# A change to a kernel

A Trainium2 kernel in Tile for eight cores. Each change is traced through the code before it is run; then its result is given, and at the end why.

## The inputs

From the reference program:

~~~python
D_MODEL = 1024
BATCH = 1
SEQ = 2048
DEPTH = 1
DEC_BATCH = 1
DEC_SEQ = 256
PAST_LEN = 128
MIX_WIDTH = D_MODEL
FNET_WIDTH = D_MODEL // 2
FNET_GROUPS = 4
FNET_GROUP_DIM = FNET_WIDTH // FNET_GROUPS
RET_WIDTH = MIX_WIDTH - FNET_WIDTH
RET_HEADS = 4
RET_HEAD_DIM = RET_WIDTH // RET_HEADS
D_FF = 4 * D_MODEL
CHUNK = 128
ROPE_BASE = 10000.0
EPS = 1e-6
N_MOD = 6
IN_WIDTH = FNET_WIDTH + 4 * RET_WIDTH
SPLITS = (FNET_WIDTH, FNET_WIDTH + RET_WIDTH, FNET_WIDTH + 2 * RET_WIDTH, FNET_WIDTH + 3 * RET_WIDTH)
DECAY_OFFSET_FWD = 0.0
DECAY_OFFSET_BWD = 0.5
kernel_name = "hymba_fnet_retnet_adaln_encoder"
_drawn_inputs = setup_float32
def setup_float32(seed: int = 0) -> dict:
    key = jax.random.key(0)
    ks = jax.random.split(key, 16)
    f32 = jnp.float32
    nrm = lambda k, shape, s: jax.random.normal(k, shape, f32) * s
    return {
        "x_prompt": nrm(ks[0], (BATCH, SEQ, D_MODEL), 1.0),
        "x_sample": nrm(ks[1], (DEC_BATCH, DEC_SEQ, D_MODEL), 1.0),
        "c_prompt": nrm(ks[2], (BATCH, D_MODEL), 1.0),
        "c_sample": nrm(ks[3], (DEC_BATCH, D_MODEL), 1.0),
        "ada_w": nrm(ks[4], (DEPTH, D_MODEL, N_MOD * D_MODEL), 0.5 * D_MODEL ** -0.5),
        "ada_b": nrm(ks[5], (DEPTH, N_MOD * D_MODEL), 0.02),
        "norm_mix": 1.0 + nrm(ks[6], (DEPTH, D_MODEL), 0.02),
        "w_in": nrm(ks[7], (DEPTH, D_MODEL, IN_WIDTH), D_MODEL ** -0.5),
        "w_fnet": nrm(ks[8], (DEPTH, FNET_GROUPS, FNET_GROUP_DIM, FNET_GROUP_DIM), FNET_GROUP_DIM ** -0.5),
        "w_out": nrm(ks[9], (DEPTH, MIX_WIDTH, D_MODEL), MIX_WIDTH ** -0.5),
        "norm_mlp": 1.0 + nrm(ks[10], (DEPTH, D_MODEL), 0.02),
        "w_mlp_in": nrm(ks[11], (DEPTH, D_MODEL, D_FF), D_MODEL ** -0.5),
        "w_mlp_out": nrm(ks[12], (DEPTH, D_FF, D_MODEL), D_FF ** -0.5),
        "norm_final": 1.0 + nrm(ks[13], (D_MODEL,), 0.02),
    }
def setup_float32(seed=0):
    import zlib
    import numpy as np
    out = dict(_drawn_inputs(seed))
    spreads = {}
    factors = {'norm_mix': 8.0, 'norm_mlp': 6.355, 'norm_final': 2.75}
    for name, (base, spread) in spreads.items():
        noise = np.random.default_rng([zlib.crc32(name.encode()), seed]).standard_normal(out[name].shape)
        drawn = base * np.exp(spread * noise) if base else spread * noise
        out[name] = __import__('jax').numpy.asarray(drawn.astype(out[name].dtype))
    for name, factor in factors.items():
        out[name] = (out[name] * factor).astype(out[name].dtype)
    return out
def setup_inputs():
    return {k: jnp.asarray(v).astype(jnp.bfloat16) for k, v in setup_float32(0).items()}
~~~

## The kernel

This version passes the check below. Parts that the changes do not touch are left out, as marked.

~~~python
import math
import numpy as np
import ml_dtypes
import concourse.bass as bass
import concourse.tile as tile
from concourse import mybir
from concourse.libnrt import PhysicalAddress, get_dma_mask_from_physical, logical_to_physical_core_id
BF = mybir.dt.bfloat16
F32 = mybir.dt.float32
ACT = mybir.ActivationFunctionType
ALU = mybir.AluOpType
AX = mybir.AxisListType
SP_, SS_ = 2048, 256
D = 1024
EPS = 1e-6
GROUPS = [list(range(8))]
_AX8 = ("core_a", "core_b", "hbm")
def input_shard_spec():
    return {
        "x_sample": (None, _AX8, None),
    }
def _bf(a):
    return np.ascontiguousarray(np.asarray(a, np.float32)).astype(ml_dtypes.bfloat16)
def _tables():
    T = {}
# ... lines 26 to 47 left out
    def rot(pos):
        ang = pos[..., None] * inv
        c, s = np.cos(ang), np.sin(ang)
        return np.stack([np.concatenate([c, c], -1), np.concatenate([-s, s], -1)], -2)
# ... lines 52 to 81 left out
def kernel(tc, ins, outs):
    nc = tc.nc
    T = {k: nc.inline_tensor(v, name="tab_" + k) for k, v in _tables().items()}
    V, S, G, PE = nc.vector, nc.scalar, nc.gpsimd, nc.tensor
    MULT, ADD, SUB = ALU.mult, ALU.add, ALU.subtract
    DEP = mybir.DependencyInfo(mybir.DependencyClass.Sync, mybir.DependencyReason.DATA)
    SCHED = mybir.DependencyInfo(mybir.DependencyClass.NoSync, mybir.DependencyReason.SCHED_ONLY)
    triggers = []
    def exchange(pairs, stream, after=None, **pat):
        outs_ = [o for o, _ in pairs]
        with tc.collective(replica_groups=GROUPS, shared_outs=outs_, sems=1, stream=stream) as cc:
            (recv,) = cc.sems
            inc = 0
            for o, i in pairs:
                inc += cc.remote_dma_broadcast_einops(o, i, remote_sem=recv, **pat)
                if after is not None:
                    tc.add_manual_dep(cc.last_trigger.ins, after.ins.name, DEP)
                if triggers:
                    tc.add_manual_dep(cc.last_trigger.ins, triggers[-1].ins.name, SCHED)
                triggers.append(cc.last_trigger)
            cc.wait_inc(recv, inc, acquire=outs_)
    def route(arm, rank):
        mine = arm.logical % 8
        node = arm.node_id_4
        me = logical_to_physical_core_id(arm.logical, node)
        peer = logical_to_physical_core_id(arm.logical - mine + rank, node)
        pa = PhysicalAddress.from_phys(peer, node_id=node)
        return pa.pnc, pa.rid, get_dma_mask_from_physical(me, peer)
    def to_rank0(pairs, bufs):
        count = len(pairs(1))
        with tc.collective(replica_groups=GROUPS, shared_outs=bufs, sems=count, stream="out") as cc:
            for arm in tc.SwitchCoreId([mybir.EngineType.Pool], n=128):
                mine = arm.logical % 8
                if mine == 0:
                    cc.wait_entry_barrier(synchronizes=bufs)
                    inc = 0
                    for r in range(1, 8):
                        me = logical_to_physical_core_id(arm.logical, arm.node_id_4)
                        peer = logical_to_physical_core_id(arm.logical + r, arm.node_id_4)
                        inc += get_dma_mask_from_physical(peer, me).bit_count()
                    for recv, (o, _, whole) in zip(cc.sems, pairs(1)):
                        cc.wait_inc(recv, inc, acquire=[whole])
                else:
                    pnc, rid, mask = route(arm, 0)
                    for recv, (o, i, _) in zip(cc.sems, pairs(mine)):
                        cc.remote_dma(o, i, remote_sem=recv, pid=pnc, routing_id=rid, dma_engine_mask=mask)
    bulk = []
    def load(out, in_, after=None, lag=2):
        d = nc.sync.dma_start(out=out, in_=in_)
        if after is not None:
            tc.add_manual_dep(d.ins, after.ins.name, DEP)
        if len(bulk) >= lag:
            tc.add_manual_dep(d.ins, bulk[-lag].ins.name, DEP)
        bulk.append(d)
        return d
    ORD = {mybir.EngineType.PE, mybir.EngineType.DVE, mybir.EngineType.Activation, mybir.EngineType.SP}
    with (tc.sbuf_pool(name="A", bufs=1) as A, tc.psum_pool(name="ps", bufs=1) as PSP,
          tc.manual_schedule(engines=ORD)):
        def mm(shape=(128, 512), dt=F32):
            return PSP.tile(list(shape), dt, name="mm", tag="mm", bufs=5)
        def trp(shape):
            return PSP.tile(list(shape), BF, name="tr", tag="tr", bufs=2)
        def small(shape):
            return PSP.tile(list(shape), F32, name="sm", tag="sm", bufs=1)
        def sb(name, shape, dt=BF, tag=None, bufs=1):
            return A.tile(list(shape), dt, name=name, tag=tag or name, bufs=bufs)
        def ring(name, shape=(128, 8, 512)):
            return A.tile(list(shape), BF, name=name, tag="w", bufs=11)
        def sl(name):
            return T[name][bass.ds(pid, 1)].squeeze(0)
        adaw = ins["ada_w"][0].rearrange("(k p) n -> p k n", p=128)
        winv = ins["w_in"][0].rearrange("(k p) n -> p k n", p=128)
# ... lines 154 to 158 left out
        S.preload_act_table_set("silu_and_others")
        win = [None] * 5
        win[0] = ring("win0")
        S.dma_start(out=win[0][:, 0:8:4, :], in_=winv[:, 0:8:4, 0:512])
        S.dma_start(out=craw[0:8, :], in_=ins["c_prompt"][0].rearrange("(k p) -> k p", p=128))
        S.dma_start(out=craw[8:16, :], in_=ins["c_sample"][0].rearrange("(k p) -> k p", p=128))
        graw = sb("graw", (56, 128))
        graw2 = sb("graw2", (16, 128))
        pid = nc.sync.partition_id()
        G.memset(identb[:], 0.0)
        G.affine_select(out=identb[:], in_=identb[:], compare_op=ALU.not_equal, fill=1.0, base=0,
                        pattern=[[-1, 128]], channel_multiplier=1)
        nc.sync.dma_start(out=adaA[:], in_=adaw[:, :, bass.ds(pid * 256, 256)])
        nc.sync.dma_start(out=xp[:, 0, :], in_=ins["x_prompt"][0][bass.ds(pid * 128, 128), :])
        nc.sync.dma_start(out=xp[:, 1, :], in_=ins["x_prompt"][0][bass.ds(pid * -128 + 1920, 128), :])
        nc.sync.dma_start(out=graw[8:56, :], in_=ins["ada_b"][0].rearrange("(k p) -> k p", p=128))
        nc.sync.dma_start(out=graw[0:8, :], in_=ins["norm_mix"][0].rearrange("(k p) -> k p", p=128))
        nc.sync.dma_start(out=xsm[:], in_=ins["x_sample"][0])
        load(win[0][:, 1:8:4, :], winv[:, 1:8:4, 0:512])
        eps = sb("eps", (128, 1), F32)
        V.memset(eps[:], EPS)
        onesb = sb("onesb", (128, 512))
        V.memset(onesb[:], 1.0)
        cT = sb("cT", (128, 8, 2, 32))
        V.memset(cT[:], 0.0)
        ssq = sb("ssq", (128, 5), F32)
        V.memset(ssq[:], 1.0)
        def warm(n, tag="mm", bufs=5):
            pw = PSP.tile([128, 512], F32, name="pw", tag=tag, bufs=bufs)
            for _ in range(n):
                PE.matmul(pw[:], lhsT=onesb[:, 0:128], rhs=onesb[:], start=True, stop=True)
        warm(8)
        csil = sb("csil", (16, 128))
        junk = sb("junk", (128, 1024), tag="rsq", bufs=2)
# ... lines 193 to 196 left out
        V.tensor_copy(cT[:, :, :, 0], pc[:].rearrange("p (c k) -> p k c", c=2))
        def mods_mm(wt, n, nm):
            pm = small([128, n])
            for k in range(8):
                for q in range(4):
                    PE.matmul(pm[q * 32:(q + 1) * 32, :], lhsT=cT[:, k, q // 2, :],
                              rhs=wt[:, k, (q % 2) * n:(q % 2 + 1) * n],
                              start=(k == 0), stop=(k == 7), skip_group_check=True)
            mo = sb("mo" + nm, (128, n))
            last = (S.copy if nm == "B" else V.tensor_copy)(mo[:], pm[:])
            mg = sb("mg" + nm, (4, 8, n), tag="st" if nm == "A" else "adaA")
            exchange([(mg[:], mo[0:128:32, :])], "m" + nm, repeat="R q f -> S q R f")
            return mg, last
        def mods_t(mg, n, bT, nm, pool=None):
            z = n // 128
            pt = pool((128, 8, z, 4), BF) if pool else trp([128, 8, z, 4])
            for r in range(8):
                for i in range(z):
                    PE.transpose(pt[:, r, i, :], mg[:, r, i * 128:(i + 1) * 128], identb[0:4, 0:4])
            mt = sb("mt" + nm, (128, 16 * z, 2), F32)
            for c in range(2):
                V.tensor_tensor(mt[:, :, c].rearrange("p (r h i) -> p r h i", r=8, h=2),
                                pt[:, :, :, 2 * c:2 * c + 2].rearrange("p r i h -> p r h i"),
                                bT.rearrange("p (r h i) -> p r h i", r=8, h=2), ADD)
            return mt
        xT = sb("xT", (128, 8, 288))
        hT = sb("hT", (128, 8, 288))
        dg = sb("dg", (128, 2, 128), tag="rt1", bufs=2)
        xns = sb("xns", (32, 1024), tag="xns")
        rawT = []
        def raw_t(t):
            pt = mm((128, 8, 128), BF)
            for k in range(8):
                PE.transpose(pt[:, k, :], xp[:, t, k * 128:(k + 1) * 128], identb[:])
            rawT.append(pt)
        junk2 = sb("junk2", (128, 1024), tag="rsq", bufs=2)
        lnv = sb("lnv", (128, 3), F32)
        rstd = sb("rstd", (128, 3), F32)
        def rst(t, P=128):
            S.activation(lnv[0:P, t:t + 1], ssq[0:P, t:t + 1], ACT.Ln, bias=eps[0:P, :], scale=1.0 / D)
            S.activation(rstd[0:P, t:t + 1], lnv[0:P, t:t + 1], ACT.Exp, scale=-0.5)
        mgA, moA = mods_mm(adaA, 128, "A")
        gT = sb("gT", (128, 72), F32)
        for a in (2, 3):
            load(win[0][:, a:8:4, :], winv[:, a:8:4, 0:512], after=moA, lag=9)
        raw_t(0)
        xt_ = [mm((128, 2, 2, 128)) for _ in range(4)]
        warm(2, "tr", 2)
        pg = trp((128, 56))
        PE.transpose(pg[:], graw[:], identb[0:56, 0:56])
        for t in range(2):
            V.scalar_tensor_tensor(junk2[:, 0:512], xp[:, t, 0:512], 1.0, xp[:, t, 0:512], MULT, MULT,
                                   accum_out=ssq[:, t:t + 1])
            S.activation(junk[:, 512:1024], xp[:, t, 512:1024], ACT.Square, accum_out=ssq[:, 3 + t:4 + t])
        V.tensor_tensor(ssq[:, 0:2], ssq[:, 0:2], ssq[:, 3:5], ADD)
        S.activation(lnv[:, 0:2], ssq[:, 0:2], ACT.Ln, bias=eps[:], scale=1.0 / D)
        S.activation(rstd[:, 0:2], lnv[:, 0:2], ACT.Exp, scale=-0.5)
        V.tensor_copy(gT[:, 0:56], pg[:])
        S.copy(xT[:, :, 0:128], rawT[0][:])
        warm(2, "tr", 2)
        mtA = mods_t(mgA, 128, gT[:, 8:24], "A")
        for t in range(2):
            V.tensor_scalar(dg[:, t, :], identb[:], rstd[:, t:t + 1], None, MULT)
        warm(1, "tr", 2)
        G1 = sb("G1", (128, 8, 2), F32)
        V.scalar_tensor_tensor(G1[:], mtA[:, 8:16, :], 1.0, gT[:, 0:8].unsqueeze(2).to_broadcast([128, 8, 2]), ADD, MULT)
        for b in (0, 2, 1, 3):
            for t in range(2):
                for k in range(2):
                    f0 = (2 * b + k) * 128
                    PE.matmul(xt_[b][:, k, t, :], lhsT=xp[:, t, f0:f0 + 128], rhs=dg[:, t, :], start=True, stop=True)
        def mod1(eng, dst, src, k, c):
            if eng is S:
                S.activation(dst, src, ACT.Identity, bias=mtA[:, k, c:c + 1], scale=G1[:, k, c:c + 1])
            else:
                V.tensor_scalar(dst, src, G1[:, k, c:c + 1], mtA[:, k, c:c + 1], MULT, ADD)
        for k in (0, 4, 1, 5, 2, 6, 3, 7):
            mod1(S if k >= 4 else V, hT[:, k, 0:256], xt_[k // 2][:, k % 2].rearrange("p t i -> p (t i)"), k, 0)
        S.activation(junk[0:32, :], xsm[:], ACT.Square, accum_out=ssq[0:32, 2:3])
        rst(2, 32)
        V.tensor_scalar(xns[:], xsm[:], rstd[0:32, 2:3], None, MULT)
        win1a = []
        def loadw(i, lag=2):
            win[i] = ring(f"win{i}")
            for a in range(2):
                d = load(win[i][:, a * 4:a * 4 + 4, :], winv[:, a * 4:a * 4 + 4, i * 512:(i + 1) * 512],
                         lag=lag if a == 0 else 2)
                if i == 1:
                    win1a.append(d)
        def cst(name, shape, dt=BF, src=None):
            t = sb("c_" + name, shape, dt)
            nc.sync.dma_start(out=t[:], in_=src if src is not None else T[name][:])
            return t
        loadw(2, 4)
        rot = cst("rot", (128, 2, 2, 128), src=sl("rot"))
        rots = cst("rots", (32, 2, 128), src=sl("rots"))
        zeta = cst("zeta", (128, 2, 2, 4), src=sl("zeta"))
        nc.sync.dma_start(out=graw2[0:8, :], in_=ins["norm_mlp"][0].rearrange("(k p) -> k p", p=128))
        nc.sync.dma_start(out=graw2[8:16, :], in_=ins["norm_final"][:].rearrange("(k p) -> k p", p=128))
        zetaf = sb("zetaf", (128, 8), F32)
        V.tensor_copy(zetaf[:].rearrange("p (t h) -> p t h", t=2), zeta[:, :, 1, :])
        loadw(3)
        gam = cst("gam", (128, 1), F32, src=sl("gam"))
        cs = cst("cs", (128, 2, 128))
        wf = cst("wf", (128, 4, 128), src=ins["w_fnet"][0].rearrange("g c d -> c g d"))
        loadw(1)
        loadw(4)
        dft_ = ring("dft", (128, 4096))
        load(dft_[:, 0:2080], sl("dft"))
        dft = dft_[:, 0:2080].rearrange("p (c f) -> p c f", c=8)
        mxt = ring("mxt", (128, 4096))
        load(mxt[:, 0:512], T["mask"][:].rearrange("p h i -> p (h i)"))
        load(mxt[:, 512:2560], sl("xi"), lag=3)
        mask = mxt[:, 0:512].rearrange("p (h i) -> p h i", h=4)
        xi = mxt[:, 512:2560].rearrange("p (a h i) -> p a h i", a=2, h=4)
        dfts = cst("dfts", (128, 2, 64), src=sl("dfts"))
        masks = cst("masks", (128, 256), src=sl("masks"))
        adaB = ring("adaB", (128, 8, 512))
        for a in range(2):
            load(adaB[:, a * 4:a * 4 + 4, :], adaw[:, a * 4:a * 4 + 4, bass.ds(pid * 512 + 2048, 512)])
        woutv = ins["w_out"][0].rearrange("(k p) n -> p k n", p=128)
        wout, wout_loads = [], []
        for i in range(2):
            wout.append(ring(f"wout{i}"))
            for a in range(2):
                wout_loads.append((wout[i][:, a * 4:a * 4 + 4, :], woutv[:, a * 4:a * 4 + 4, i * 512:(i + 1) * 512]))
# ... lines 323 to 327 left out
        def proj(i, t):
            ps = mm()
            for j, k in enumerate((0, 4, 1, 5, 2, 6, 3, 7)):
                PE.matmul(ps[:], lhsT=hT[:, k, t * 128:(t + 1) * 128], rhs=win[i][:, k, :],
                          start=(j == 0), stop=(j == 7))
            return ps
        def rotary(dst, src, cosb, sina, sinb, P, nm, E=V, ops=None):
            t1 = sb("rt1" + nm, (P, 4, 128), tag="rt1", bufs=2)
            t2 = sb("rt2" + nm, (P, 4, 2, 64), tag="rt2", bufs=2)
            s4 = src.rearrange("p (h z d) -> p h z d", h=4, z=2)
            todo = [
                (t1[:], src.rearrange("p (h d) -> p h d", h=4), cosb.unsqueeze(1).to_broadcast([P, 4, 128]), MULT),
                (t2[:, :, 0, :], s4[:, :, 1, :], sina.unsqueeze(1).to_broadcast([P, 4, 64]), MULT),
                (t2[:, :, 1, :], s4[:, :, 0, :], sinb.unsqueeze(1).to_broadcast([P, 4, 64]), MULT),
                (dst, t1[:].rearrange("p h d -> p (h d)"), t2[:].rearrange("p h z d -> p (h z d)"), ADD)]
            for args in todo:
                if ops is None:
                    E.tensor_tensor(*args)
                else:
                    ops.append(lambda args=args: E.tensor_tensor(*args))
        ug = sb("ug", (128, 8, 2, 512), tag="big")
        S.copy(u[:, 0, :], proj(0, 0)[:])
        raw_t(1)
        S.copy(u[:, 1, :], proj(0, 1)[:])
        pt2 = trp([128, 8, 32])
        for k in range(8):
            PE.transpose(pt2[:, k, :], xns[:, k * 128:(k + 1) * 128], identb[0:32, 0:32])
        exchange([(ug[:], u[:])], "u", after=win1a[0], repeat="R p t f -> S p R t f")
        for k in range(8):
            mod1(V, hT[:, k, 256:288], pt2[:, k, :], k, 1)
        for t in range(2):
            raw = sb(f"rawk{t}", (128, 512), tag="raw", bufs=2)
            S.copy(raw[:], proj(2, t)[:])
            rotary(kr[:, t, :], raw[:], rot[:, t, 0, :], rot[:, t, 1, 0:64], rot[:, t, 1, 64:128], 128, f"k{t}")
            if t == 1:
                S.copy(xT[:, :, 128:256], rawT[1][:])
        pt = trp([128, 8, 32])
        for k in range(8):
            PE.transpose(pt[:, k, :], xsm[:, k * 128:(k + 1) * 128], identb[0:32, 0:32])
        S.copy(xT[:, :, 256:288], pt[:])
        pg = trp([128, 16])
        PE.transpose(pg[:], graw2[:], identb[0:16, 0:16])
        V.tensor_copy(gT[:, 56:72], pg[:])
        vz = sb("vz", (128, 2, 2, 512), tag="xp")
        for t in range(2):
            S.copy(v[:, t, :], proj(3, t)[:])
            V.tensor_tensor(vz[:, t, 0, :].rearrange("p (h e) -> p h e", h=4),
                            v[:, t, :].rearrange("p (h e) -> p h e", h=4),
                            zeta[:, t, 0, :].unsqueeze(2).to_broadcast([128, 4, 128]), MULT)
            for h in range(4):
                S.activation(vz[:, t, 1, h * 128:(h + 1) * 128], v[:, t, h * 128:(h + 1) * 128], ACT.Copy,
                             scale=zetaf[:, t * 4 + h:t * 4 + h + 1])
        rawq = [sb(f"rawq{t}", (128, 512), tag="raw", bufs=2) for t in range(2)]
        def rotary_ops(t):
            ops = []
            rotary(qr[:, t, :], rawq[t][:], rot[:, t, 0, :], rot[:, t, 1, 0:64], rot[:, t, 1, 64:128], 128, f"q{t}",
                   ops=ops)
            return ops
        def rotary_q(t):
            for op in rotary_ops(t):
                op()
# ... lines 389 to 393 left out
        def uo_op(c):
            V.tensor_tensor(ulo[:, c], ulo[:, c], uhi[:, c], SUB)
# ... lines 396 to 435 left out
        rotary(sp[:, 3, :], raws[:, 1, :], rots[:, 0, :], rots[:, 1, 0:64], rots[:, 1, 64:128], 32, "qs", G)
        def qk_t(src):
            pt = trp([128, 4, 2, 128])
            for t in range(2):
                for h in range(4):
                    PE.transpose(pt[:, h, t, :], src[:, t, h * 128:(h + 1) * 128], identb[:])
            return pt
        kTs = sb("kTs", (128, 4, 2, 128), tag="raws")
        qTs = sb("qTs", (128, 4, 32))
        def sample_t():
            pt = trp([128, 4, 2, 128])
            for jc in range(2):
                for h in range(4):
                    PE.transpose(pt[:, h, jc, :], sgv[:, jc, 1, h * 128:(h + 1) * 128], identb[:])
            S.copy(kTs[:], pt[:])
            pt = trp([128, 4, 32])
            for h in range(4):
                PE.transpose(pt[:, h, :], sp[:, 3, h * 128:(h + 1) * 128], identb[0:32, 0:32])
            S.copy(qTs[:], pt[:])
        kT = sb("kT", (128, 4, 2, 128), tag="rsq", bufs=2)
        qT = sb("qT", (128, 4, 256))
        cdw = sb("cdw", (128, 3, 4, 128))
        pkt = qk_t(kr)
        pcd = []
        for i in range(2):
            pcd.append(mm())
            PE.matmul(pcd[i][:], lhsT=cs[:, i, :], rhs=wf[:].rearrange("c g d -> c (g d)"), start=True, stop=True)
        S.preload_act_table_set("silu_and_others")
        S.copy(kT[:], pkt[:])
        pid_a = nc.partition_id(engines=[mybir.EngineType.SP, mybir.EngineType.Activation])
        sgl = sb("sgl", (128, 4, 288))
        for m in range(4):
            ps = mm()
            for k in range(8):
                PE.matmul(ps[:, 0:288], lhsT=win[4][:, k, m * 128:(m + 1) * 128], rhs=hT[:, k, :],
                          start=(k == 0), stop=(k == 7))
            S.activation(sgl[:, m, :], ps[:, 0:288], ACT.Silu)
            if m < 2:
                S.copy(cdw[:, m].rearrange("p g d -> p (g d)"), pcd[m][:])
            if m == 1:
                pqt = qk_t(qr)
                S.copy(qT[:].rearrange("p h (t i) -> p h t i", t=2), pqt[:])
            if m == 2:
                S.activation(cdw[:, 2].rearrange("p g d -> p (g d)"), pcd[1][:], ACT.Copy, scale=-1.0)
        S.preload_act_table_set("natural_log_exp_and_others")
        for i, (o, src) in enumerate(wout_loads):
            load(o, src, after=scan_op if i == 0 else None)
        wmiv = ins["w_mlp_in"][0].rearrange("(k p) n -> p k n", p=128)
        wmov = ins["w_mlp_out"][0].rearrange("(k p) n -> p k n", p=128)
        wmi, wmo = [], []
        for i in range(8):
            wmi.append(ring(f"wmi{i}"))
            load(wmi[i][:], wmiv[:, :, i * 512:(i + 1) * 512])
        for i in range(8):
            wmo.append(ring(f"wmo{i}", (128, 4, 1024)))
            load(wmo[i][:], wmov[:, i * 4:(i + 1) * 4, :])
        mixT = sb("mixT", (128, 8, 288))
        qx = sb("qx", (128, 2, 4, 256), tag="xp")
        for dr in range(2):
            (G if dr else V).tensor_tensor(qx[:, dr], qT[:], xi[:, dr], MULT)
        def rnorm_a(ps, P, nm):
            sq = sb("rsq" + nm, (P, 512), F32, tag="rsq", bufs=2)
            S.activation(sq[:], ps[0:P, :], ACT.Square)
            s1 = sb("rs1" + nm, (P, 4), F32, tag="rs1", bufs=3)
            V.tensor_reduce(s1[:], sq[:].rearrange("p (h e) -> p h e", h=4), AX.X, ADD)
            return ps, P, nm, s1
        def rnorm_b(st_):
            ps, P, nm, s1 = st_
            s2 = sb("rs2" + nm, (P, 4), F32, tag="rs2", bufs=3)
            S.activation(s2[:], s1[:], ACT.Ln, bias=eps[0:P, :], scale=1.0 / 128)
            s3 = sb("rs3" + nm, (P, 4), F32, tag="rs3", bufs=3)
            S.activation(s3[:], s2[:], ACT.Exp, scale=-0.5)
            rn = sb("rn" + nm, (P, 4, 128), tag="rn", bufs=3)
            V.tensor_tensor(rn[:], ps[0:P, :].rearrange("p (h e) -> p h e", h=4),
                            s3[:].unsqueeze(2).to_broadcast([P, 4, 128]), MULT)
            return rn
        PQ = sb("PQ", (128, 2304))
        PQ0, PQ1 = (PQ[:, t * 1024:t * 1024 + 1024].rearrange("p (g z k) -> p g z k", g=4, z=2) for t in range(2))
        PQs = PQ[:, 2048:2304].rearrange("p (g z k) -> p g z k", g=4, z=2)
        def fnet_half(ps, g, par):
            for c in range(8):
                PE.matmul(ps[:, par * 130:(par + 1) * 130], lhsT=(ulo if par else ue)[:, c, g * 128:(g + 1) * 128],
                          rhs=dft[:, c, par * 130:(par + 1) * 130], start=(c == 0), stop=(c == 7))
        def fnet_evac(ps, g):
            f = ps[:, 0:260].rearrange("p (a z m) -> p z m a", a=2, z=2)
            S.copy(PQ0[:, g].rearrange("p z (m a) -> p z m a", a=2), f[:, :, 0:64, :])
            base = ps[:, 0:260]
            src = bass.AP(base.tensor, base.offset + 64, [list(base.ap[0]), [65, 2], [-1, 64], [129, 2]])
            V.tensor_copy(PQ1[:, g].rearrange("p z (n a) -> p z n a", a=2), src)
        def fnet_dft(g):
            ps = mm()
            fnet_half(ps, g, 0)
            fnet_half(ps, g, 1)
            fnet_evac(ps, g)
        def fnet_sample():
            ps = mm((128, 4, 2, 32))
            for g in range(4):
                for jc in range(2):
                    PE.matmul(ps[:, g].rearrange("p z k -> p (z k)"), lhsT=sgv[:, jc, 0, g * 128:(g + 1) * 128],
                              rhs=dfts[:, jc, :], start=(jc == 0), stop=(jc == 1))
            S.copy(PQs, ps[:])
        def fnet_w(g):
            ps = mm()
            for lo, hi, src, w in ((0, 128, PQ0, 1), (128, 256, PQ1, 2), (256, 288, PQs, 1)):
                for z in range(2):
                    PE.matmul(ps[:, lo:hi], lhsT=cdw[:, w if z else 0, g, :], rhs=src[:, g, z, :],
                              start=(z == 0), stop=(z == 1))
            S.copy(mixT[:, g, :], ps[:, 0:288])
# ... lines 544 to 550 left out
        def uo_half(g):
            fnet_half(psf[g], g, 1)
            fnet_evac(psf[g], g)
# ... lines 554 to 557 left out
        mgB, _ = mods_mm(adaB, 256, "B")
        pss = PSP.tile([128, 2, 4, 32], F32, name="pss", tag="tr", bufs=2)
# ... lines 560 to 580 left out
        def rn_t(rn, P, lo):
            pt = trp([128, 4, P])
            for h in range(4):
                PE.transpose(pt[:, h, :], rn[:, h, :], identb[0:P, 0:P])
            V.tensor_tensor(mixT[:, 4:8, lo:lo + P], pt[:], sgl[:, :, lo:lo + P], MULT)
        ps = mm()
# ... lines 587 to 599 left out
        G2 = sb("G2", (128, 8, 2), F32)
        V.scalar_tensor_tensor(G2[:], mtB[:, 16:24, :], 1.0, gT[:, 56:64].unsqueeze(2).to_broadcast([128, 8, 2]), ADD, MULT)
        for g in range(2, 4):
            fnet_w(g)
        rn2 = rnorm_b(rss)
        gdiag = sb("gdiag", (128, 8, 128), tag="u")
        def parts(lo, hi):
            if lo < 256:
                yield lo, min(hi, 256), 0
            if hi > 256:
                yield max(lo, 256), hi, 1
        def resid(dst, ps, base, gate, m, lo, hi):
            for a, b, c in parts(lo, hi):
                V.scalar_tensor_tensor(dst[:, m, a:b], ps[:, a - lo:b - lo], gate[:, m, c:c + 1], base[:, m, a:b],
                                       MULT, ADD)
        x1T = sb("x1T", (128, 8, 288), tag="hT")
        x2T = sb("x2T", (128, 8, 288), tag="PQ")
        h2T = sb("h2T", (128, 8, 288), tag="ue")
        aT = sb("aT", (128, 32, 288), tag="big")
        ys = []
        korder = [0, 1, 4, 5, 6, 7, 2, 3]
        fill = []
        def flush(n=99):
            for _ in range(min(n, len(fill))):
                fill.pop(0)()
        def w_out(lo, hi, first=None):
            n = hi - lo
            box = []
            pre = {}
            def some(m, js):
                if m not in pre:
                    pre[m] = mm()
                for j in js:
                    k = korder[j]
                    PE.matmul(pre[m][:, 0:n], lhsT=wout[m // 4][:, k, (m % 4) * 128:(m % 4 + 1) * 128],
                              rhs=mixT[:, k, lo:hi], start=(j == 0), stop=(j == 7))
            for m in range(8):
                some(m, range(8))
                if first and m == 4:
                    first()
                ps = pre[m]
                flush(2 if len(fill) > 3 else 0)
                resid(x1T, ps, xT, gt1, m, lo, hi)
                sq = sb(f"sq{lo}{m}", (128, n), tag="sq", bufs=4)
                (V if lo == 0 else G).tensor_tensor(sq[:], x1T[:, m, lo:hi], x1T[:, m, lo:hi], MULT)
                def stat(sq=sq, m=m):
                    if m == 0:
                        box.append(small([128, n]))
                    PE.matmul(box[0][:], lhsT=onesb[:, 0:128], rhs=sq[:], start=(m == 0), stop=(m == 7))
                fill.append(stat)
            def norm():
                ln = sb(f"ln{lo}", (128, n), F32, tag="ln", bufs=2)
                S.activation(ln[:], box[0][:], ACT.Ln, bias=eps[:], scale=1.0 / D)
                rs = sb(f"rs{lo}", (128, n), tag="rs", bufs=2)
                S.activation(rs[:], ln[:], ACT.Exp, scale=-0.5)
                tmp = sb(f"tmp{lo}", (128, 8, n), tag="s4a")
                box.append(tmp)
                V.tensor_tensor(tmp[:], x1T[:, :, lo:hi], rs[:].unsqueeze(1).to_broadcast([128, 8, n]), MULT)
            def mod(k):
                for a, b, c in parts(lo, hi):
                    if lo == 0 and k % 4 != 2:
                        S.activation(h2T[:, k, a:b], box[1][:, k, a - lo:b - lo], ACT.Identity,
                                     bias=sh2[:, k, c:c + 1], scale=G2[:, k, c:c + 1])
                    else:
                        V.tensor_scalar(h2T[:, k, a:b], box[1][:, k, a - lo:b - lo], G2[:, k, c:c + 1],
                                        sh2[:, k, c:c + 1], MULT, ADD)
            fill.append(norm)
            for k in range(8):
                fill.append(lambda k=k: mod(k))
        def mlp_in(lo, hi, m0, m1):
            n = hi - lo
            for m in range(m0, m1):
                ps = mm()
                for k in range(8):
                    PE.matmul(ps[:, 0:n], lhsT=wmi[m // 4][:, k, (m % 4) * 128:(m % 4 + 1) * 128],
                              rhs=h2T[:, k, lo:hi], start=(k == 0), stop=(k == 7))
                rl = sb(f"rl{lo}{m}", (128, n), tag="rl", bufs=3)
                S.activation(rl[:], ps[:, 0:n], ACT.Relu)
                V.tensor_tensor(aT[:, m, lo:hi], rl[:], rl[:], MULT)
                flush(2)
        def mlp_out(lo, hi, nm):
# ... lines 681 to 683 left out
            for m in range(8):
                ps = mm()
                for k in range(32):
# ... lines 687 to 690 left out
                    if m == 0 and k == 24:
                        flush()
                resid(x2T, ps, x1T, gt2, m, lo, hi)
                V.tensor_tensor(sqo[:, m, :], x2T[:, m, lo:hi], x2T[:, m, lo:hi], MULT)
                def stat(m=m):
                    if m == 0:
                        box.append(small([n, 1]))
                    PE.matmul(box[0][:], lhsT=sqo[:, m, :], rhs=onesb[:, 0:1], start=(m == 0), stop=(m == 7))
                fill.append(stat)
            def half(h):
                py = PSP.tile([n, 512], F32, name="py", tag="tr", bufs=2)
                for k in range(4):
                    PE.matmul(py[:, k * 128:(k + 1) * 128], lhsT=x2T[:, h * 4 + k, lo:hi], rhs=gdiag[:, h * 4 + k, :],
                              start=True, stop=True)
                return py
            def fin():
                ln = sb(f"fl{nm}", (n, 1), F32)
                S.activation(ln[:], box[0][:], ACT.Ln, bias=eps[0:n, :], scale=1.0 / D)
                rs = sb(f"fr{nm}", (n, 1), F32)
                S.activation(rs[:], ln[:], ACT.Exp, scale=-0.5)
                y = sb(f"y{nm}", (n, 2, 512), tag={"a": "st", "b": "pso", "c": "kr"}[nm])
                py = [half(0), half(1)]
                S.activation(y[:, 0, :], py[0][:], ACT.Copy, scale=rs[:])
                V.tensor_scalar(y[:, 1, :], py[1][:], rs[:], None, MULT)
                ys.append((y, lo, hi))
            fill.append(fin)
        def late_t():
            rn_t(rn2, 32, 256)
        w_out(0, 128, late_t)
        w_out(128, 288)
        mlp_in(0, 128, 0, 12)
        for k in range(8):
            fill.append(lambda k=k: V.tensor_scalar(gdiag[:, k, :], identb[:], gT[:, 64 + k:65 + k], None, MULT))
        mlp_in(128, 288, 0, 12)
        mlp_in(0, 288, 12, 32)
        flush()
        mlp_out(0, 128, "a")
        mlp_out(128, 240, "b")
        mlp_out(240, 288, "c")
        flush()
        ga = [ring(f"ga{h}") for h in range(2)]
        gb = [ring("gb0"), sb("gb1", (128, 8, 512), tag="ue")]
        gc = sb("gc", (128, 3, 1024), tag="sg_")
        ya, yb, yc = (y for y, _, _ in ys)
        def pairs(r):
            out = []
            for h in range(2):
                out.append((ga[h][:, r, :], ya[:, h, :], ga[h][:, 1:8, :]))
            for h in range(2):
                out.append((gb[h][0:112, 7 - r, :], yb[:, h, :], gb[h][0:112, 0:7, :]))
            for h in range(2):
                hs = slice(h * 512, h * 512 + 512)
                p0 = 16 * (7 - r)
                out.append((gc[p0:p0 + 16, 0, hs], yc[0:16, h, :], gc[:, 0, hs]))
                q = 32 * (r % 4)
                out.append((gc[q:q + 32, 1 + r // 4, hs], yc[16:48, h, :], gc[:, 1:3, hs]))
            return out
        to_rank0(pairs, [ga[0][:], ga[1][:], gb[0][:], gb[1][:], gc[:]])
        oa = outs[0][0][0:1024, :].rearrange("(r q) d -> q r d", q=128)
        ob = outs[0][0][1024:2048, :].rearrange("(r q) d -> q r d", q=128)
        oc = outs[0][0][1024:2048, :].rearrange("(r q) d -> r q d", q=128)
        o1 = outs[1][0]
        def last_store(eng, h):
            hs = slice(h * 512, h * 512 + 512)
            return [eng.dma_start(out=oc[0:7, 112:128, hs], in_=gc[0:112, 0, hs]),
                    eng.dma_start(out=o1[32:128, hs], in_=gc[32:128, 1, hs]),
                    eng.dma_start(out=o1[128:256, hs], in_=gc[:, 2, hs])]
        with tc.If(pid_a == 0):
            nc.sync.dma_start(out=oa[:, 0, :], in_=ya[:].rearrange("p h f -> p (h f)"))
            for h in range(2):
                nc.sync.dma_start(out=oa[:, 1:8, h * 512:h * 512 + 512], in_=ga[h][:, 1:8, :])
            nc.sync.dma_start(out=ob[0:112, 7, :], in_=yb[:].rearrange("p h f -> p (h f)"))
            for h in range(2):
                gbd = nc.sync.dma_start(out=ob[0:112, 0:7, h * 512:h * 512 + 512], in_=gb[h][0:112, 0:7, :])
            nc.sync.dma_start(out=outs[0][0][2032:2048, :], in_=yc[0:16].rearrange("p h f -> p (h f)"))
            nc.sync.dma_start(out=o1[0:32, :], in_=yc[16:48].rearrange("p h f -> p (h f)"))
            last_store(nc.sync, 0)
            for d in last_store(S, 1):
                tc.add_manual_dep(d.ins, gbd.ins.name, DEP)
~~~

## The check

Each version is built for the chip and then run in the instruction-level simulator with its race detector on. The run must end, and the outputs must be finite and agree with the reference within bounds. A version can fail by a data race, a semaphore race, a deadlock, NaN or inf, wrong values, a read of memory that it has not written, or a refusal by the build. The simulator fills memory that was never written with NaN and refuses most reads of bytes that still belong to an earlier tile. Tile gives a tile its slot at its first write; tiles of one tag take their slots in the order in which the code first writes them, while other ready work may be reordered; a deadlock over slots is found when the kernel is built.

## Change 1, to the kernel above

~~~diff
--- before.py
+++ after.py
@@ -119,12 +119,13 @@
                         me = logical_to_physical_core_id(arm.logical, arm.node_id_4)
                         peer = logical_to_physical_core_id(arm.logical + r, arm.node_id_4)
                         inc += get_dma_mask_from_physical(peer, me).bit_count()
-                    for recv, (o, _, whole) in zip(cc.sems, pairs(1)):
-                        cc.wait_inc(recv, inc, acquire=[whole])
+                    for recv, (parts_, whole) in zip(cc.sems, pairs(1)):
+                        cc.wait_inc(recv, inc * len(parts_), acquire=[whole])
                 else:
                     pnc, rid, mask = route(arm, 0)
-                    for recv, (o, i, _) in zip(cc.sems, pairs(mine)):
-                        cc.remote_dma(o, i, remote_sem=recv, pid=pnc, routing_id=rid, dma_engine_mask=mask)
+                    for recv, (parts_, _) in zip(cc.sems, pairs(mine)):
+                        for o, i in parts_:
+                            cc.remote_dma(o, i, remote_sem=recv, pid=pnc, routing_id=rid, dma_engine_mask=mask)
     bulk = []
     def load(out, in_, after=None, lag=2):
         d = nc.sync.dma_start(out=out, in_=in_)
@@ -174,7 +175,10 @@
         nc.sync.dma_start(out=graw[8:56, :], in_=ins["ada_b"][0].rearrange("(k p) -> k p", p=128))
         nc.sync.dma_start(out=graw[0:8, :], in_=ins["norm_mix"][0].rearrange("(k p) -> k p", p=128))
         nc.sync.dma_start(out=xsm[:], in_=ins["x_sample"][0])
-        load(win[0][:, 1:8:4, :], winv[:, 1:8:4, 0:512])
+        cs = sb("c_cs", (128, 2, 128))
+        nc.sync.dma_start(out=cs[:], in_=T["cs"][:])
+        wf = sb("c_wf", (128, 4, 128))
+        nc.sync.dma_start(out=wf[:], in_=ins["w_fnet"][0].rearrange("g c d -> c g d"))
         eps = sb("eps", (128, 1), F32)
         V.memset(eps[:], EPS)
         onesb = sb("onesb", (128, 512))
@@ -225,7 +229,7 @@
         xns = sb("xns", (32, 1024), tag="xns")
         rawT = []
         def raw_t(t):
-            pt = mm((128, 8, 128), BF)
+            pt = PSP.tile([128, 8, 128], BF, name="rawt", tag="sm", bufs=1) if t else mm((128, 8, 128), BF)
             for k in range(8):
                 PE.transpose(pt[:, k, :], xp[:, t, k * 128:(k + 1) * 128], identb[:])
             rawT.append(pt)
@@ -237,7 +241,7 @@
             S.activation(rstd[0:P, t:t + 1], lnv[0:P, t:t + 1], ACT.Exp, scale=-0.5)
         mgA, moA = mods_mm(adaA, 128, "A")
         gT = sb("gT", (128, 72), F32)
-        for a in (2, 3):
+        for a in (1, 2, 3):
             load(win[0][:, a:8:4, :], winv[:, a:8:4, 0:512], after=moA, lag=9)
         raw_t(0)
         xt_ = [mm((128, 2, 2, 128)) for _ in range(4)]
@@ -252,12 +256,17 @@
         S.activation(lnv[:, 0:2], ssq[:, 0:2], ACT.Ln, bias=eps[:], scale=1.0 / D)
         S.activation(rstd[:, 0:2], lnv[:, 0:2], ACT.Exp, scale=-0.5)
         V.tensor_copy(gT[:, 0:56], pg[:])
+        raw_t(1)
         S.copy(xT[:, :, 0:128], rawT[0][:])
         warm(2, "tr", 2)
         mtA = mods_t(mgA, 128, gT[:, 8:24], "A")
         for t in range(2):
             V.tensor_scalar(dg[:, t, :], identb[:], rstd[:, t:t + 1], None, MULT)
-        warm(1, "tr", 2)
+        cdw = sb("cdw", (128, 3, 4, 128))
+        pcd = []
+        for i in range(2):
+            pcd.append(PSP.tile([128, 512], F32, name="pcd", tag="tr", bufs=2))
+            PE.matmul(pcd[i][:], lhsT=cs[:, i, :], rhs=wf[:].rearrange("c g d -> c (g d)"), start=True, stop=True)
         G1 = sb("G1", (128, 8, 2), F32)
         V.scalar_tensor_tensor(G1[:], mtA[:, 8:16, :], 1.0, gT[:, 0:8].unsqueeze(2).to_broadcast([128, 8, 2]), ADD, MULT)
         for b in (0, 2, 1, 3):
@@ -274,7 +283,11 @@
             mod1(S if k >= 4 else V, hT[:, k, 0:256], xt_[k // 2][:, k % 2].rearrange("p t i -> p (t i)"), k, 0)
         S.activation(junk[0:32, :], xsm[:], ACT.Square, accum_out=ssq[0:32, 2:3])
         rst(2, 32)
+        V.tensor_copy(xT[:, :, 128:256], rawT[1][:])
+        V.tensor_copy(cdw[:, 0].rearrange("p g d -> p (g d)"), pcd[0][:])
         V.tensor_scalar(xns[:], xsm[:], rstd[0:32, 2:3], None, MULT)
+        for i in (1, 2):
+            V.tensor_scalar(cdw[:, i].rearrange("p g d -> p (g d)"), pcd[1][:], 1.0 if i == 1 else -1.0, None, MULT)
         win1a = []
         def loadw(i, lag=2):
             win[i] = ring(f"win{i}")
@@ -297,8 +310,6 @@
         V.tensor_copy(zetaf[:].rearrange("p (t h) -> p t h", t=2), zeta[:, :, 1, :])
         loadw(3)
         gam = cst("gam", (128, 1), F32, src=sl("gam"))
-        cs = cst("cs", (128, 2, 128))
-        wf = cst("wf", (128, 4, 128), src=ins["w_fnet"][0].rearrange("g c d -> c g d"))
         loadw(1)
         loadw(4)
         dft_ = ring("dft", (128, 4096))
@@ -347,7 +358,6 @@
                     ops.append(lambda args=args: E.tensor_tensor(*args))
         ug = sb("ug", (128, 8, 2, 512), tag="big")
         S.copy(u[:, 0, :], proj(0, 0)[:])
-        raw_t(1)
         S.copy(u[:, 1, :], proj(0, 1)[:])
         pt2 = trp([128, 8, 32])
         for k in range(8):
@@ -359,8 +369,6 @@
             raw = sb(f"rawk{t}", (128, 512), tag="raw", bufs=2)
             S.copy(raw[:], proj(2, t)[:])
             rotary(kr[:, t, :], raw[:], rot[:, t, 0, :], rot[:, t, 1, 0:64], rot[:, t, 1, 64:128], 128, f"k{t}")
-            if t == 1:
-                S.copy(xT[:, :, 128:256], rawT[1][:])
         pt = trp([128, 8, 32])
         for k in range(8):
             PE.transpose(pt[:, k, :], xsm[:, k * 128:(k + 1) * 128], identb[0:32, 0:32])
@@ -454,12 +462,7 @@
             S.copy(qTs[:], pt[:])
         kT = sb("kT", (128, 4, 2, 128), tag="rsq", bufs=2)
         qT = sb("qT", (128, 4, 256))
-        cdw = sb("cdw", (128, 3, 4, 128))
         pkt = qk_t(kr)
-        pcd = []
-        for i in range(2):
-            pcd.append(mm())
-            PE.matmul(pcd[i][:], lhsT=cs[:, i, :], rhs=wf[:].rearrange("c g d -> c (g d)"), start=True, stop=True)
         S.preload_act_table_set("silu_and_others")
         S.copy(kT[:], pkt[:])
         pid_a = nc.partition_id(engines=[mybir.EngineType.SP, mybir.EngineType.Activation])
@@ -470,13 +473,9 @@
                 PE.matmul(ps[:, 0:288], lhsT=win[4][:, k, m * 128:(m + 1) * 128], rhs=hT[:, k, :],
                           start=(k == 0), stop=(k == 7))
             S.activation(sgl[:, m, :], ps[:, 0:288], ACT.Silu)
-            if m < 2:
-                S.copy(cdw[:, m].rearrange("p g d -> p (g d)"), pcd[m][:])
             if m == 1:
                 pqt = qk_t(qr)
                 S.copy(qT[:].rearrange("p h (t i) -> p h t i", t=2), pqt[:])
-            if m == 2:
-                S.activation(cdw[:, 2].rearrange("p g d -> p (g d)"), pcd[1][:], ACT.Copy, scale=-1.0)
         S.preload_act_table_set("natural_log_exp_and_others")
         for i, (o, src) in enumerate(wout_loads):
             load(o, src, after=scan_op if i == 0 else None)
@@ -610,8 +609,11 @@
                 yield max(lo, 256), hi, 1
         def resid(dst, ps, base, gate, m, lo, hi):
             for a, b, c in parts(lo, hi):
-                V.scalar_tensor_tensor(dst[:, m, a:b], ps[:, a - lo:b - lo], gate[:, m, c:c + 1], base[:, m, a:b],
-                                       MULT, ADD)
+                o, p_, b_ = dst[:, m, a:b], ps[:, a - lo:b - lo], base[:, m, a:b]
+                if c and dst is x2T:
+                    o = o.rearrange("p (z i) -> p i z", z=2)
+                    p_, b_ = (t.rearrange("p (i z) -> p i z", z=2) for t in (p_, b_))
+                V.scalar_tensor_tensor(o, p_, gate[:, m, c:c + 1], b_, MULT, ADD)
         x1T = sb("x1T", (128, 8, 288), tag="hT")
         x2T = sb("x2T", (128, 8, 288), tag="PQ")
         h2T = sb("h2T", (128, 8, 288), tag="ue")
@@ -638,15 +640,20 @@
                 if first and m == 4:
                     first()
                 ps = pre[m]
-                flush(2 if len(fill) > 3 else 0)
+                flush({6: 1}.get(m, 0) if lo == 0 else {2: 2, 3: 1, 4: 2, 5: 2, 6: 3}.get(m, 0))
                 resid(x1T, ps, xT, gt1, m, lo, hi)
-                sq = sb(f"sq{lo}{m}", (128, n), tag="sq", bufs=4)
+                sq = sb(f"sq{lo}{m}", (128, n), tag="sq", bufs=5)
                 (V if lo == 0 else G).tensor_tensor(sq[:], x1T[:, m, lo:hi], x1T[:, m, lo:hi], MULT)
-                def stat(sq=sq, m=m):
-                    if m == 0:
+                if m % 4 == 0:
+                    acc = sq
+                else:
+                    G.tensor_tensor(acc[:], acc[:], sq[:], ADD)
+                def stat(sq=acc, m=m):
+                    if m == 3:
                         box.append(small([128, n]))
-                    PE.matmul(box[0][:], lhsT=onesb[:, 0:128], rhs=sq[:], start=(m == 0), stop=(m == 7))
-                fill.append(stat)
+                    PE.matmul(box[0][:], lhsT=onesb[:, 0:128], rhs=sq[:], start=(m == 3), stop=(m == 7))
+                if m % 4 == 3:
+                    fill.append(stat)
             def norm():
                 ln = sb(f"ln{lo}", (128, n), F32, tag="ln", bufs=2)
                 S.activation(ln[:], box[0][:], ACT.Ln, bias=eps[:], scale=1.0 / D)
@@ -710,8 +717,9 @@
                 S.activation(rs[:], ln[:], ACT.Exp, scale=-0.5)
                 y = sb(f"y{nm}", (n, 2, 512), tag={"a": "st", "b": "pso", "c": "kr"}[nm])
                 py = [half(0), half(1)]
-                S.activation(y[:, 0, :], py[0][:], ACT.Copy, scale=rs[:])
-                V.tensor_scalar(y[:, 1, :], py[1][:], rs[:], None, MULT)
+                for a, b in (((0, 256), (256, 512)) if nm == "c" else ((0, 512),)):
+                    S.activation(y[:, 0, a:b], py[0][:, a:b], ACT.Copy, scale=rs[:])
+                    V.tensor_scalar(y[:, 1, a:b], py[1][:, a:b], rs[:], None, MULT)
                 ys.append((y, lo, hi))
             fill.append(fin)
         def late_t():
@@ -735,26 +743,26 @@
         def pairs(r):
             out = []
             for h in range(2):
-                out.append((ga[h][:, r, :], ya[:, h, :], ga[h][:, 1:8, :]))
+                out.append(([(ga[h][:, r, :], ya[:, h, :])], ga[h][:, 1:8, :]))
             for h in range(2):
-                out.append((gb[h][0:112, 7 - r, :], yb[:, h, :], gb[h][0:112, 0:7, :]))
-            for h in range(2):
-                hs = slice(h * 512, h * 512 + 512)
-                p0 = 16 * (7 - r)
-                out.append((gc[p0:p0 + 16, 0, hs], yc[0:16, h, :], gc[:, 0, hs]))
-                q = 32 * (r % 4)
-                out.append((gc[q:q + 32, 1 + r // 4, hs], yc[16:48, h, :], gc[:, 1:3, hs]))
+                out.append(([(gb[h][0:112, 7 - r, :], yb[:, h, :])], gb[h][0:112, 0:7, :]))
+            p0 = 16 * (r - 1)
+            for q in (0, 2, 1, 3):
+                qs = slice(q * 256, q * 256 + 256)
+                src = yc[:, q // 2, q % 2 * 256:q % 2 * 256 + 256]
+                out.append(([(gc[112 - 16 * r:128 - 16 * r, 0, qs], src[0:16]), (gc[p0:p0 + 16, 1, qs], src[16:32]),
+                             (gc[p0:p0 + 16, 2, qs], src[32:48])], gc[0:112, :, qs]))
             return out
         to_rank0(pairs, [ga[0][:], ga[1][:], gb[0][:], gb[1][:], gc[:]])
         oa = outs[0][0][0:1024, :].rearrange("(r q) d -> q r d", q=128)
         ob = outs[0][0][1024:2048, :].rearrange("(r q) d -> q r d", q=128)
         oc = outs[0][0][1024:2048, :].rearrange("(r q) d -> r q d", q=128)
         o1 = outs[1][0]
-        def last_store(eng, h):
-            hs = slice(h * 512, h * 512 + 512)
-            return [eng.dma_start(out=oc[0:7, 112:128, hs], in_=gc[0:112, 0, hs]),
-                    eng.dma_start(out=o1[32:128, hs], in_=gc[32:128, 1, hs]),
-                    eng.dma_start(out=o1[128:256, hs], in_=gc[:, 2, hs])]
+        def last_store(eng, q):
+            qs = slice(q * 256, q * 256 + 256)
+            return [eng.dma_start(out=oc[0:7, 112:128, qs], in_=gc[0:112, 0, qs]),
+                    eng.dma_start(out=o1[32:256, qs].rearrange("(p a) d -> p a d", a=2),
+                                  in_=gc[0:112, 1:3, qs])]
         with tc.If(pid_a == 0):
             nc.sync.dma_start(out=oa[:, 0, :], in_=ya[:].rearrange("p h f -> p (h f)"))
             for h in range(2):
@@ -762,8 +770,9 @@
             nc.sync.dma_start(out=ob[0:112, 7, :], in_=yb[:].rearrange("p h f -> p (h f)"))
             for h in range(2):
                 gbd = nc.sync.dma_start(out=ob[0:112, 0:7, h * 512:h * 512 + 512], in_=gb[h][0:112, 0:7, :])
-            nc.sync.dma_start(out=outs[0][0][2032:2048, :], in_=yc[0:16].rearrange("p h f -> p (h f)"))
-            nc.sync.dma_start(out=o1[0:32, :], in_=yc[16:48].rearrange("p h f -> p (h f)"))
+            for d in ([S.dma_start(out=outs[0][0][2032:2048, :], in_=yc[0:16].rearrange("p h f -> p (h f)")),
+                       S.dma_start(out=o1[0:32, :].rearrange("(i z) d -> z i d", z=2), in_=yc[16:48].rearrange("p h f -> p (h f)"))]
+                      + last_store(S, 2) + last_store(S, 3)):
+                tc.add_manual_dep(d.ins, gbd.ins.name, SCHED)
             last_store(nc.sync, 0)
-            for d in last_store(S, 1):
-                tc.add_manual_dep(d.ins, gbd.ins.name, DEP)
+            last_store(nc.sync, 1)
~~~

### Trace

1. The hunks, in order.
 - `to_rank0`: each semaphore now serves a list `parts_`, and the wait becomes `inc * len(parts_)`.
 - Prologue: the `win[0]` `1:8:4` load leaves; `cs` and `wf` (tags `c_cs`, `c_wf`) load there.
 - `raw_t`: t=1 takes PSUM tag `sm`.
 - Load loop runs over (1, 2, 3).
 - `raw_t(1)` moves up; `warm(1, "tr", 2)` becomes two `pcd` tiles in tag `tr`; `cdw` is allocated early.
 - V evacuates `rawT[1]` and `pcd`.
 - The old `cs`/`wf`, `raw_t(1)`, `xT`, `pcd` and `cdw` lines go.
 - `resid`: permuted sample columns for `x2T`.
 - `w_out`: new flush counts, `sq` bufs 5, sums of four on G, two `stat` matmuls.
 - `fin`: "c" in column halves.
 - `pairs`, `last_store` and the final stores: new `gc` layout in four 256-column quarters.

2. Semaphore count. `count = len(pairs(1))` is 2+2+4 = 8, as before. The ga and gb entries have one part, giving `inc`. Each quarter has three parts on one `recv`. Each of seven senders runs `for o, i in parts_: cc.remote_dma(...)` three times with the same mask, so arrivals total 3·`inc`, which is the wait. Could a partial count pass the wait? It asks for everything that ever arrives, which is the condition the Trainium skill sets for several DMAs sharing a semaphore. The order (0, 2, 1, 3) does not depend on r, so index and semaphore agree on every rank.

3. Regions in `gc`. Plane 0: `112-16*r`, r=1 gives 96:112, r=4 gives 48:64, r=7 gives 0:16. Planes 1 and 2: `p0 = 16*(r-1)`, r=1 gives 0:16, r=4 48:64, r=7 96:112. No two senders overlap. Partitions 112:128 get nothing; are they read? `last_store` reads `gc[0:112, 0, qs]` and `gc[0:112, 1:3, qs]`, both inside the acquired `gc[0:112, :, qs]`. Closed.

4. Sample permutation. For "c", lo=240, so `parts` yields (240, 256, 0) and (256, 288, 1). With c=1, `o.rearrange("p (z i) -> p i z", z=2)` has shape [128, 16, 2], and the inputs use "(i z)". Token 2i+z lands in column 256+16z+i. Base and PSUM operand are each read at the token's own place, only `dst` takes the new column order, and `dst` is another tensor (`x2T`, with base `x1T`), so nothing is overwritten in place. `sqo`, the statistic and `half` take columns of the permuted `x2T`, so y row 16+16z+i holds token 2i+z, scaled by its own `rs`. Part of `mlp_out` is left out; the printed lines index both consistently. The operand is two free dimensions on VectorE with one PSUM input, which the engine allows.

5. Stores. `src[16:32]` is z=0 and goes to plane 1; `src[32:48]` is z=1 to plane 2, at partition 16(r-1)+i. `o1[32:256, qs].rearrange("(p a) d -> p a d", a=2)` puts partition p, plane a at row 32+2p+a = 32r+2i+a. For r=1, i=0, z=1 that is row 33; for r=7, i=15, z=1 it is 255. Correct. Rank 0: `(i z) d -> z i d` walks z outermost against `yc[16:48]`, so row 16+16z+i goes to 2i+z. Its shapes are [2,16,1024] against [32,1024]: does a DMA accept that? The unchanged store `oc[0:7, 112:128, ...]` against `gc[0:112, 0, ...]` already pairs a 3-D side with a flattened one by element order. Plane 0 row 7-r goes to `oc[7-r, 112:128]`, unchanged. The quarters tile 1024 columns once.

6. Final ordering. The edge to `gbd` changes from `DEP` to `SCHED`, so the S stores no longer wait for that DMA. What was the wait guarding? `gbd` reads `gb` and writes `ob` rows q 0:112; the S stores read `yc` and `gc` and write rows 112:128 and `o1`. The bytes are disjoint, and Tile's own dependencies wait for `yc` writes and the `gc` acquires. S waiting on Pool creates no circle, because Pool's waits depend on other cores' sends and the barrier, not on these stores.

7. PSUM `sm`. `raw_t(1)` is [128, 8, 128] bf16, 2048 bytes, one bank. Before it, `pm` of "A" is released by `moA` on V, which precedes in program order. Its reader is `V.tensor_copy(xT[:, :, 128:256], rawT[1][:])`, after eight `mod1` calls. Does PE need `sm` again before that? Printed later uses are `mods_mm(adaB, ...)` and `stat`; PE reaches those after the projections. V's preceding work needs only `xt_`, which uses four `mm` slots besides `rawT[0]`, five of five. No circle.

8. PSUM `tr`. Sequence on PE: pw, pg, pw, `mods_t` pt, pcd0, pcd1, then pt2. pcd1 may need pt's slot, released by the two V adds to `mtA`, which wait only on `mgA` and `gT`. pt2 needs pcd0, released by the `cdw[:, 0]` copy on V, which lies after `mod1`. The `mod1` operations wait on `xt_` matmuls, placed between pcd1 and `proj`, ahead of pt2. The next `trp` (from `xsm`) needs pcd1, read by two `tensor_scalar` calls just after `xns`; `xns` waits only on S. It resolves in order. `cdw[:, 0..2]` get pcd0, pcd1, and −pcd1: the same three values as before.

9. Who writes `cs` and `wf` before PE reads them? The two new SP DMAs, ahead of the SP wait on `moA`. `win[0]` columns 1 and 5 load in the loop, before `proj(0, 0)`. `bulk` holds 3 entries after the loop as before (1+2 earlier, 0+3 now), so `loadw(2, 4)` finds the same count. `xp` is read by the earlier `raw_t(1)`, well before `vz` reuses its tag.

10. `w_out`, lo=0. `acc` is sq0 at m=0; G adds sq1 to sq3; m=3 appends `stat` with default `sq=acc`, that is sq0. m=4 rebinds to sq4. m=6 flushes one, which is stat3: it opens `box` with start true. m=7 appends stat7, then norm and eight mods: 10 entries. In lo=128 the flushes are 2+1+2+2+3 = 10, exactly those, while the second stat3 joins at the back at m=3. So every lo=0 `mod` is emitted before `mlp_in(0, 128, ...)` reads `h2T`. Left over are stat3, stat7, norm and eight mods, 11, against 24 pops in the first `mlp_in`, before `mlp_in(128, 288, ...)`.

11. `sq` slots, five. Taking the strictest case, a rotating slot: tile 5 (V, m=5) waits for sq0, freed by stat3 on PE after the m=6 matmuls. Those need `mm` slots from older `resid` calls, not from sq5. Tile 9 waits for tile 4, freed by stat7 at lo=128 m=2. Tile 13 waits for tile 8, freed by the second stat3 in `mlp_in`; that needs G only through tile 11. `resid` and `mod` never read `sq`, so V and S do not stall behind G there. No cycle.

12. `box` in `sm`: the second `small` comes after the first norm's Ln is emitted. Between start and stop the other matmuls sit in other banks. Rounding: the sums of four are bf16 roundings of about 2^-9 each, averaged over 128 partitions by the matmul; far below a visible change in `rs`. GpSimd touches only SBUF in the adds. The `sq` growth is one slot of 320 bytes.

13. `fin` for "c" writes four disjoint 256-column pieces of `yc` from two live `py` tiles, two `tr` slots. All four are written before the sends read them.

14. Weighing. No certain fault emerged. The riskiest new access is the read of `gc[0:112, 1:3, qs]` after three sends per peer on one semaphore; `cc.wait_inc(recv, inc * len(parts_), acquire=[whole])` closes it. What remains is unseen: how the builder treats the cross-engine `SCHED` edge and more remote DMAs per collective. The forecast is a pass.

Verdict before the run: it passes the check (chance of passing: 83 in 100).

### Result

The version passed the check.

## Why change 1 passed

A near version read memory that it had not written, or went out of bounds:

~~~text
concourse.bass_interp.WorkerFailure: Worker process crashed during simulation: 1 (exit code 1), 2 (exit code 1), 3 (exit code 1), 4 (exit code 1), 5 (exit code 1), 6 (exit code 1), 7 (exit code 1), 8 (exit code 1)
Worker 1 raised RuntimeError: Attempt to read data for sbuf tensor h2T_1029 (id: 129) accessed memory that's potentially conflicting with
- ue_474 (line 148, id: 66)
(The other workers' errors are in this exception's `raised`, and on stderr.)
~~~

From that version to this one:

~~~diff
--- before.py
+++ after.py
@@ -641,5 +641,5 @@
                     first()
                 ps = pre[m]
-                flush(2 if len(fill) > 3 else 1 if m == 6 else 0)
+                flush({6: 1}.get(m, 0) if lo == 0 else {2: 2, 3: 1, 4: 2, 5: 2, 6: 3}.get(m, 0))
                 resid(x1T, ps, xT, gt1, m, lo, hi)
                 sq = sb(f"sq{lo}{m}", (128, n), tag="sq", bufs=5)
~~~

The place most easily broken is the hand-off of `h2T` through `fill`. After `w_out(0, 128, late_t)` the list holds stat7, `norm` and eight `mod` calls, 10 entries. `mlp_in(0, 128, 0, 12)` reads `h2T[:, k, 0:128]` for all eight k before its first `flush(2)`, so all 10 must be popped within `w_out(128, 288)`. `{2: 2, 3: 1, 4: 2, 5: 2, 6: 3}` pops exactly 10. The second stat3 joins behind the mods.

The near version's `flush(2 if len(fill) > 3 else 1 if m == 6 else 0)` pops 2 at each of m = 0 to 3, which are stat7, `norm` and mods 0 to 5. Appending stat3 leaves 3 entries, which is not above 3, so m = 4 and 5 pop nothing. m = 6 pops mod 6. `mod(7)` stays behind, and the first k = 7 matmul of `mlp_in` reads `h2T[:, 7, 0:128]` unwritten. `h2T` has `tag="ue"`, and the message names `h2T_1029` against `ue_474`. It does not name the slice, so the slice is a recount.

The rule is in the code: Python order emits the read before the write, so the read cannot be made to wait for that write. That the bytes still count as the old tile's comes from the message.

The trace in hindsight. The forecast was right. Step 10 decided it: 10 queued, 10 popped, and the near version's failure shows this is the count that matters.

False steps:
- Step 2: "the condition the Trainium skill sets". The skill advises one semaphore per in-flight slot; safety here is that the wait equals the full sum, 3·`inc`.
- Step 6: "S waiting on Pool". `cc.wait_inc` executes nothing by default; the stores' own reads of acquired buffers wait.
- Step 7: "needs only `xt_`". `mod1` also reads `mtA` and `G1`, hence `mgA`.
- Step 8: "`xns` waits only on S". It also reads `xsm`, loaded by SP.
- Step 11: "V and S do not stall behind G there". They read no sum in `sq`, but `norm` reads `box[0]`, which `stat` fills from the sums that G adds, so S, and V behind it, do wait for G; those adds come earlier on G, so no circle follows.

None changes the outcome. Step 4 rested partly on the left-out part of `mlp_out`. The pass settles the `SCHED` edge and the extra sends for the simulator; no chip run is shown.

To carry over. Where a change retimes deferred calls popped from a list, count entries queued against entries popped, trip by trip, up to the first instruction that reads what the last deferred call writes.
